# A change to a kernel

A Trainium2 kernel in Tile. Each change is traced through the code before it is run; then its result is given, and at the end why.

## The inputs

From the reference program:

~~~python
D_MODEL = 2048
BATCH = 1
SEQ = 256
DEPTH = 1
DEC_BATCH = 8
DEC_SEQ = 8
PAST_LEN = 2048
PAGE_SIZE = 128
META_TOKENS = 16
D_INNER = 2 * D_MODEL
SSD_HEAD_DIM = 64
SSD_HEADS = D_INNER // SSD_HEAD_DIM
SSD_STATE = 128
SSD_GROUPS = 8
SSD_CONV_W = 4
SSD_CHUNK = 128
SSD_CONV_DIM = D_INNER + 2 * SSD_GROUPS * SSD_STATE
SC_WIDTH = D_MODEL
SC_CONV_W = 3
PROJ_COLS = D_INNER + SSD_CONV_DIM + SSD_HEADS + 4 * SC_WIDTH + 2 * D_MODEL
EPS = 1e-6
kernel_name = "hybrid_ssd_shortconv_gated_decode_step"
_drawn_inputs = setup_inputs
def setup_inputs(seed: int = 0) -> dict:
    key = jax.random.key(seed)
    ks = jax.random.split(key, 24)
    f32 = jnp.float32
    nrm = lambda k, shp, s: jax.random.normal(k, shp, f32) * s
    dt0 = jnp.exp(jax.random.uniform(ks[10], (DEPTH, SSD_HEADS), f32,
                                     np.log(1e-3).astype(np.float32), np.log(1e-1).astype(np.float32)))
    dt_bias = dt0 + jnp.log(-jnp.expm1(-dt0))
    return {
        "x_prompt": nrm(ks[0], (BATCH, SEQ, D_MODEL), 1.0),
        "x_sample": nrm(ks[1], (DEC_BATCH, DEC_SEQ, D_MODEL), 1.0),
        "state_ssd_conv": nrm(ks[2], (DEPTH, DEC_BATCH, SSD_CONV_W - 1, SSD_CONV_DIM), 1.0),
        "state_ssm": nrm(ks[3], (DEPTH, DEC_BATCH, SSD_HEADS, SSD_HEAD_DIM, SSD_STATE), 0.5),
        "state_sconv": nrm(ks[4], (DEPTH, DEC_BATCH, SC_CONV_W - 1, SC_WIDTH), 1.0),
        "meta_tokens": nrm(ks[5], (META_TOKENS, D_MODEL), 1.0),
        "norm_w": 1.0 + nrm(ks[6], (DEPTH, D_MODEL), 0.02),
        "w_in": nrm(ks[7], (DEPTH, D_MODEL, PROJ_COLS), D_MODEL ** -0.5),
        "ssd_conv_w": nrm(ks[8], (DEPTH, SSD_CONV_W, SSD_CONV_DIM), SSD_CONV_W ** -0.5),
        "ssd_conv_b": nrm(ks[9], (DEPTH, SSD_CONV_DIM), 0.02),
        "dt_bias": dt_bias,
        "a_log": jnp.log(jax.random.uniform(ks[11], (DEPTH, SSD_HEADS), f32, 1.0, 16.0)),
        "d_skip": 1.0 + nrm(ks[12], (DEPTH, SSD_HEADS), 0.1),
        "ssd_norm_w": 1.0 + nrm(ks[13], (DEPTH, D_INNER), 0.02),
        "w_ssd_out": nrm(ks[14], (DEPTH, D_INNER, D_MODEL), D_INNER ** -0.5),
        "sconv_w": nrm(ks[15], (DEPTH, SC_CONV_W, SC_WIDTH), SC_CONV_W ** -0.5),
        "w_sconv_out": nrm(ks[16], (DEPTH, SC_WIDTH, D_MODEL), SC_WIDTH ** -0.5),
        "w_o": nrm(ks[17], (DEPTH, D_MODEL, D_MODEL), D_MODEL ** -0.5),
        "final_norm_w": 1.0 + nrm(ks[18], (D_MODEL,), 0.02),
    }
def setup_inputs(seed=0):
    import zlib
    import numpy as np
    out = dict(_drawn_inputs(seed))
    spreads = {}
    factors = {}
    for name, (base, spread) in spreads.items():
        noise = np.random.default_rng([zlib.crc32(name.encode()), seed]).standard_normal(out[name].shape)
        drawn = base * np.exp(spread * noise) if base else spread * noise
        out[name] = __import__('jax').numpy.asarray(drawn.astype(out[name].dtype))
    for name, factor in factors.items():
        out[name] = (out[name] * factor).astype(out[name].dtype)
    return out
~~~

## The kernel

This version passes the check below. Parts that the changes do not touch are left out, as marked.

~~~python
from contextlib import ExitStack
import concourse.bass as bass
import concourse.tile as tile
from concourse import mybir
from concourse._compat import with_exitstack
F32 = mybir.dt.float32
F32R = mybir.dt.float32r
AF = mybir.ActivationFunctionType
ALU = mybir.AluOpType
PSUM = bass.MemoryType.PSUM
P = 128
T = 336
META = 16
TV = T - META
DM = 2048
KT = DM // P
NB = 8
NG = 8
# ... lines 19 to 27 stand in the diff
    return ap.bitcast(F32)
def bc(ap, shape):
    return ap.to_broadcast(shape)
@with_exitstack
def tile_hybrid_step(ctx, tc, xT, w1, w2, wdt, wso, wsc, wo, cmask, vec, hvec, convst, sconvst, h0T,
                     yT, convo, ssmp, ssms, sconvo):
    nc = tc.nc
    mult, add, sub = ALU.mult, ALU.add, ALU.subtract
    keep = ctx.enter_context(tc.tile_pool(name="keep", bufs=1))
    wp = ctx.enter_context(tc.tile_pool(name="wp", bufs=3))
    ps = ctx.enter_context(tc.tile_pool(name="ps", bufs=2, space=PSUM))
    dr = ctx.enter_context(tc.tile_pool(name="dr", bufs=1, space=bass.MemoryType.DRAM))
    mb_d = dr.tile([KT, P, TV], F32, name="mb_d")
    sg_d = dr.tile([KT, P, TV], F32, name="sg_d")
    V = keep.tile([P, V_ALL], F32, name="V")
    CR = keep.tile([P, C_ALL], F32R, name="CR")
    HV = keep.tile([NH, 2], F32, name="HV")
# ... lines 45 to 62 stand in the diff
    m1R, m1qR, onesR = CR[:, C_M1:C_M1 + P], CR[:80, C_M1Q:C_M1Q + 80], CR[:, C_ONE:C_ONE + P]
    uR, uqR = CR[:, C_U:C_U + P], CR[:80, C_UQ:C_UQ + 80]
# ... lines 65 to 72 stand in the diff
        raw = wp.tile([P, 1024], F32, name="wraw")
        nc.sync.dma_start(raw[:, :n], src)
        hi = wp.tile([P, 1024], F32R, name="whi")
        nc.scalar.activation(hi[:, :n], raw[:, :n], AF.Copy)
        lo = wp.tile([P, 1024], F32R, name="wlo")
        nc.vector.tensor_tensor(lo[:, :n], raw[:, :n], fb(hi[:, :n]), sub)
        return hi, lo
    def mm(out, hi, lo, xh, xl, base, nk, k0, first, last, m=P):
        for k in range(nk):
            w = hi[:, base + k * m:base + k * m + m]
            nc.tensor.matmul(out, w, xh(k0 + k), start=first and k == 0, stop=False)
            nc.tensor.matmul(out, w, xl(k0 + k), start=False, stop=False)
        for k in range(nk):
            w = lo[:, base + k * m:base + k * m + m]
            nc.tensor.matmul(out, w, xh(k0 + k), start=False, stop=last and k == nk - 1)
    def unit(src, xh, xl, n):
        pt = ps.tile([P, 512], F32, name="pj")
        for half in range(2):
            hi, lo = wblk(src[:, half * 1024:half * 1024 + 1024])
            mm(pt[:, :n], hi, lo, xh, xl, 0, 8, half * 8, half == 0, half == 1)
        return pt[:, :n]
    def proj(src, t0):
        return unit(src, lambda k: hhi[:, k, t0:T], lambda k: hlo[:, k, t0:T], T - t0)
    def rstd(pool, sums, t0, inv, eps):
        spans = [(a, min(a + P, T - t0)) for a in range(0, T - t0, P)]
        pt_ = ps.tile([P, 512], F32, name="ms")
        for c, (a, b) in enumerate(spans):
            for i, sq in enumerate(sums):
                nc.tensor.matmul(pt_[:b - a, c:c + 1], sq[:, a:b], ones[:, 0:1],
                                 start=i == 0, stop=i == len(sums) - 1)
        m = pool.tile([P, 3], F32, name="rs_m", bufs=1)
        r = pool.tile([P, 3], F32, name="rs_r", bufs=1)
        n = spans[-1][1] - spans[-1][0]
# ... lines 106 to 137 stand in the diff
            nc.vector.tensor_tensor(ups[:, :, 2:10], c_s[:, 258:].rearrange("p (b t) -> p b t", t=8),
                                    ph[:, 258:].rearrange("p (b t) -> p b t", t=8), mult)
            nc.gpsimd.tensor_copy(ups[:, :, 0:2], SCS[:, j, 1:9, :])
            nc.gpsimd.tensor_copy(SCS[:, j, 0, :], up[:, 256:258])
            nc.gpsimd.tensor_copy(SCS[:, j, 1:9, :], ups[:, :, 8:10])
            uc = pa.tile([P, 336], F32, name="uc")
# ... lines 144 to 154 stand in the diff
                                    th[:, 256:].rearrange("p (b t) -> p b t", t=8),
                                    uc[:, 256:336].rearrange("p (b t) -> p b t", t=10)[:, :, 2:10], mult)
# ... lines 157 to 162 stand in the diff
            nc.scalar.activation(th, pg, AF.Tanh, scale=0.5)
# ... lines 164 to 245 stand in the diff
    def hv(ap, g):
        return ap[:, 8 * g:8 * g + 8].unsqueeze(2)
    with tc.tile_pool(name="pb", bufs=2) as pb:
        pads = [pb.tile([P, 363], F32, name=f"pad{i}", bufs=1) for i in range(2)]
# ... lines 250 to 255 stand in the diff
            npad[0] += 1
            smp = pad[:, 275:363].rearrange("p (b t) -> p b t", t=11)
            nc.scalar.activation(pad[:, 3 + t0:275], pp[:, :272 - t0], AF.Copy)
            nc.scalar.activation(smp[:, :, 3:11], pp[:, 272 - t0:].rearrange("p (b t) -> p b t", t=8), AF.Copy)
            nc.gpsimd.tensor_copy(smp[:, :, 0:3], CS[:, j, 1:9, :])
            nc.gpsimd.tensor_copy(CS[:, j, 0, :], pad[:, 272:275])
            nc.gpsimd.tensor_copy(CS[:, j, 1:9, :], smp[:, :, 8:11])
            i0 = META if t0 else 0
            acc = pb.tile([P, 360], F32, name="cacc")
            nc.scalar.activation(acc[:, i0:], pad[:, i0:360], AF.Identity, bias=col(V_CB, j), scale=col(V_CW, 4 * j))
            for k in range(1, 4):
                nc.vector.scalar_tensor_tensor(acc[:, i0:], pad[:, i0 + k:360 + k], col(V_CW, 4 * j + k),
                                               acc[:, i0:], mult, add)
            th = pb.tile([P, 360], F32, name="cth", bufs=1)
            nc.scalar.activation(th[:, i0:], acc[:, i0:], AF.Tanh)
            nc.vector.scalar_tensor_tensor(out[:, i0:272], th[:, i0:272], 1.0, acc[:, i0:272], add, mult)
            nc.vector.scalar_tensor_tensor(
# ... lines 273 to 350 stand in the diff
                        h = 2 * t + q
                        nc.tensor.matmul(yb[q * HP:(q + 1) * HP, t * n:t * n + n],
                                         xdt[:n, h * HP:(h + 1) * HP],
# ... lines 354 to 441 stand in the diff
                    m = 2 * mp + i
                    pp = ps.tile([P, 512], F32, name="pj")
                    mm(pp[:, :TV], hi, lo, lambda k: yh[:, k, :], lambda k: yl[:, k, :], 512 * i, 4, 0, True, True)
                    if g == 0:
# ... lines 446 to 492 stand in the diff
    i = np.arange(P)
    c[:, C_ID:C_ID + P] = np.eye(P)
    c[:, C_U:C_U + P] = i[:, None] <= i[None]
    c[:, C_M1:C_M1 + P] = i[:, None] > i[None]
    q = np.arange(80)
    seg = np.where(q < 16, 0, 1 + (q - 16) // 8)
    same = seg[:, None] == seg[None]
    c[:80, C_UQ:C_UQ + 80] = (q[:, None] <= q[None]) & same
    c[:80, C_M1Q:C_M1Q + 80] = (q[:, None] > q[None]) & same
    c[:, C_ONE:C_ONE + P] = 1
    b, r, t = i // 32, i % 32 // 8, i % 8
    for kind, pick in enumerate((r % 2 == 0, r % 2 == 1, r < 2, r >= 2)):
# ... lines 505 to 511 stand in the diff
def _arrays(i):
    import numpy as np
    i = {k: np.asarray(v) for k, v in i.items()}
    f = np.ascontiguousarray
    x = np.concatenate([i["meta_tokens"], i["x_prompt"][0], i["x_sample"].reshape(64, DM)], 0)
    w = i["w_in"][0]
    def ptiles(v):
        return v.reshape(-1, P).T
# ... lines 520 to 522 left out
    vec = np.concatenate([
# ... lines 524 to 557 left out
def kernel(**inputs):
# ... lines 559 to 567 left out
    ssmp = r["ssmp"].transpose(0, 2, 1).reshape(1, 1, NH, HP, P)
# ... lines 569 to 572 left out
~~~

## The check

Each version is built for the chip and then run in the instruction-level simulator with its race detector on. The run must end, and the outputs must be finite and agree with the reference within bounds. A version can fail by a data race, a semaphore race, a deadlock, NaN or inf, wrong values, a read of memory that it has not written, or a refusal by the build. The simulator fills memory that was never written with NaN and refuses most reads of bytes that still belong to an earlier tile. Tile gives a tile its slot at its first write; tiles of one tag take their slots in the order in which the code first writes them, while other ready work may be reordered; a deadlock over slots is found when the kernel is built.

## Change 1, to the kernel above

~~~diff
--- before.py
+++ after.py
@@ -19,9 +19,10 @@
 NH = 64
 HP = 64
 EPS = 1e-6
+NSTEP = 25
 C_ID, C_U, C_M1, C_UQ, C_M1Q, C_ONE = 0, 128, 256, 384, 464, 544
-C_SX, C_SY, C_SEG = 672, 1696, 1728
-C_ALL = 1736
+C_SX, C_SE, C_SY, C_SEG = 672, 1696, 1824, 1904
+C_ALL = 1912
 V_CW, V_CB, V_NW, V_SNW, V_SCW, V_FW, V_D = 0, 192, 240, 256, 288, 336, 352
 V_ALL = 384
 def fb(ap):
@@ -45,18 +46,11 @@
     CS = keep.tile([P, 48, 9, 3], F32, name="CS")
     SCS = keep.tile([P, KT, 9, 2], F32, name="SCS")
     ya = keep.tile([P, KT, T], F32, name="ya")
-    hhi = keep.tile([P, KT, T], F32R, name="hhi", tag="bighi")
-    hlo = keep.tile([P, KT, T], F32R, name="hlo", tag="biglo")
+    hhi = keep.tile([P, KT, T], F32R, name="hhi")
+    hlo = keep.tile([P, KT, T], F32R, name="hlo")
+    nc.sync.dma_start(V, vec)
     for q in range(4):
         nc.sync.dma_start(ya[:, 4 * q:4 * q + 4, :], xT[:, 4 * q:4 * q + 4, :])
-    with tc.tile_pool(name="p0", bufs=1) as p0:
-        craw = p0.tile([P, C_ALL], F32, name="craw")
-        nc.sync.dma_start(craw, cmask)
-        nc.vector.tensor_copy(CR, craw)
-    nc.sync.dma_start(V, vec)
-    nc.sync.dma_start(HV, hvec)
-    nc.sync.dma_start(SCS, sconvst)
-    nc.sync.dma_start(CS, convst)
     CM = fb(CR)
     ident = CM[:, C_ID:C_ID + P]
     ones = CM[:, C_ONE:C_ONE + P]
@@ -65,8 +59,8 @@
     U, UQ = CM[:, C_U:C_U + P], CM[:80, C_UQ:C_UQ + 80]
     mhalf = keep.tile([P, 1], F32, name="mhalf")
     nc.vector.memset(mhalf, -0.5)
-    nc.vector.tensor_scalar(V[:, V_CW:V_CW + 240], V[:, V_CW:V_CW + 240], 0.5, None, mult)
-    nc.vector.tensor_scalar(V[:, V_SCW:V_SCW + 48], V[:, V_SCW:V_SCW + 48], 0.5, None, mult)
+    nc.gpsimd.tensor_scalar(V[:, V_CW:V_CW + 240], V[:, V_CW:V_CW + 240], 0.5, None, mult)
+    nc.gpsimd.tensor_scalar(V[:, V_SCW:V_SCW + 48], V[:, V_SCW:V_SCW + 48], 0.5, None, mult)
     def col(base, i):
         return V[:, base + i:base + i + 1]
     def wblk(src, n=1024):
@@ -106,32 +100,70 @@
         for q, k in ((slice(0, 2), P), (slice(2, 3), n)):
             nc.vector.tensor_scalar(m[:k, q], pt_[:k, q], inv, eps, mult, add)
             nc.gpsimd.tensor_tensor(r[:k, q], m[:k, q], bc(mhalf[:k], [k, q.stop - q.start]), ALU.pow)
+        yield
         pb_ = ps.tile([P, 512], F32, name="ms")
         for c, (a, b) in enumerate(spans):
             dg = pool.tile([P, P], F32, name="rs_d", tag="cbm", bufs=2)
             nc.vector.tensor_scalar(dg[:b - a, :b - a], ident[:b - a, :b - a], r[:b - a, c:c + 1], None, mult)
             nc.tensor.matmul(pb_[:, a:b], ones[:b - a, :], dg[:b - a, :b - a], start=True, stop=True)
+        yield
         return pb_[:, :T - t0]
+    def run(gen):
+        while True:
+            try:
+                next(gen)
+            except StopIteration as e:
+                return e.value
+    lah = keep.tile([P, 3, NH], F32R, name="lah")
+    lal = keep.tile([P, 3, NH], F32R, name="lal")
+    dtt = keep.tile([P, 3, NH], F32, name="dtt")
+    tet = keep.tile([P, 3, NH], F32, name="tet")
+    eat = keep.tile([P, 3, NH], F32, name="eat")
+    eaY = keep.tile([P, NH], F32, name="eaY")
+    cdec = keep.tile([P, 3, NH], F32, name="cdec")
+    decS = keep.tile([P, NB, NH], F32, name="decS")
+    CH = ((0, P), (P, P), (2 * P, 80))
     with tc.tile_pool(name="pa", bufs=2) as pa:
+        uhi = pa.tile([P, KT, T], F32R, name="uhi", tag="vhi", bufs=1)
+        ulo = pa.tile([P, KT, T], F32R, name="ulo", tag="vlo", bufs=1)
+        for k in range(KT):
+            nc.scalar.activation(uhi[:, k, :], ya[:, k, :], AF.Copy, scale=col(V_NW, k))
+            nc.vector.scalar_tensor_tensor(ulo[:, k, :], ya[:, k, :], col(V_NW, k), fb(uhi[:, k, :]), mult, sub)
+        def uproj(src, t0):
+            return unit(src, lambda k: uhi[:, k, t0:T], lambda k: ulo[:, k, t0:T], T - t0)
+        pc0 = uproj(w2[16], 14)
+        ph0 = uproj(w2[32], 14)
         sacc = pa.tile([P, T], F32, name="sacc", bufs=1)
         for k in range(KT):
             sq = pa.tile([P, T], F32, name="sq") if k else sacc
             nc.scalar.activation(sq, ya[:, k, :], AF.Square)
             if k:
-                nc.vector.tensor_tensor(sacc, sacc, sq, add)
-        rs = rstd(pa, [sacc], 0, 1.0 / DM, EPS)
+                nc.gpsimd.tensor_tensor(sacc, sacc, sq, add)
+        for o in range(0, C_ALL, C_ALL // 2):
+            craw = wp.tile([P, 1024], F32, name="craw", tag="wraw")
+            nc.sync.dma_start(craw[:, :C_ALL // 2], cmask[:, o:o + C_ALL // 2])
+            nc.vector.tensor_copy(CR[:, o:o + C_ALL // 2], craw[:, :C_ALL // 2])
+        nc.sync.dma_start(SCS, sconvst)
+        nc.sync.dma_start(HV, hvec)
+        nc.sync.dma_start(CS, convst)
+        rs = run(rstd(pa, [sacc], 0, 1.0 / DM, EPS))
+        rsb = pa.tile([P, T], F32, name="rsb", bufs=1)
+        nc.scalar.activation(rsb, rs, AF.Copy)
+        rs2 = pa.tile([P, T], F32, name="rs2", bufs=1)
+        nc.vector.tensor_tensor(rs2, rsb, rs, mult)
         for k in range(KT):
             hf = pa.tile([P, T], F32, name="hf")
-            nc.vector.scalar_tensor_tensor(hf, ya[:, k, :], col(V_NW, k), rs, mult, mult)
+            nc.vector.scalar_tensor_tensor(hf, ya[:, k, :], col(V_NW, k), rsb, mult, mult)
             nc.scalar.activation(hhi[:, k, :], hf, AF.Copy)
             nc.vector.tensor_tensor(hlo[:, k, :], hf, fb(hhi[:, k, :]), sub)
-        vhi = pa.tile([P, KT, TV], F32R, name="vhi", bufs=1)
-        vlo = pa.tile([P, KT, TV], F32R, name="vlo", bufs=1)
         for j in range(KT):
-            pc = proj(w2[16 + j], 14)
+            pr = proj if j else uproj
+            pc = proj(w2[16 + j], 14) if j else pc0
             c_s = pa.tile([P, T - 14], F32, name="c_s")
             nc.scalar.activation(c_s, pc, AF.Copy)
-            ph = proj(w2[32 + j], 14)
+            ph = proj(w2[32 + j], 14) if j else ph0
+            if j == 0:
+                nc.vector.tensor_tensor(c_s, c_s, rs2[:, 14:], mult)
             up = pa.tile([P, 338], F32, name="up")
             ups = up[:, 258:338].rearrange("p (b t) -> p b t", t=10)
             nc.vector.tensor_tensor(up[:, :258], c_s[:, :258], ph[:, :258], mult)
@@ -144,11 +176,19 @@
             nc.vector.tensor_scalar(uc, up[:, 0:336], col(V_SCW, 3 * j), None, mult)
             nc.vector.scalar_tensor_tensor(uc, up[:, 1:337], col(V_SCW, 3 * j + 1), uc, mult, add)
             nc.vector.scalar_tensor_tensor(uc, up[:, 2:338], col(V_SCW, 3 * j + 2), uc, mult, add)
-            pz = proj(w2[48 + j], META)
+            pz = pr(w2[48 + j], META)
             th = pa.tile([P, TV], F32, name="thz")
+            if j == 0:
+                zf = pa.tile([P, TV], F32, name="zf", bufs=1)
+                nc.vector.tensor_tensor(zf, pz, rsb[:, META:], mult)
+                pz = zf
             nc.scalar.activation(th, pz, AF.Tanh, scale=0.5)
             nc.vector.scalar_tensor_tensor(th, th, 1.0, pz, add, mult)
-            pb = proj(w2[j], META)
+            pb = pr(w2[j], META)
+            if j == 0:
+                nc.vector.tensor_tensor(th, th, rsb[:, META:], mult)
+                vhi = pa.tile([P, KT, TV], F32R, name="vhi", bufs=1)
+                vlo = pa.tile([P, KT, TV], F32R, name="vlo", bufs=1)
             nc.vector.tensor_tensor(th, th, pb, mult)
             nc.vector.tensor_tensor(th[:, :256], th[:, :256], uc[:, :256], mult)
             nc.vector.tensor_tensor(th[:, 256:].rearrange("p (b t) -> p b t", t=8),
@@ -157,6 +197,77 @@
             nc.scalar.activation(vhi[:, j, :], th, AF.Copy)
             nc.vector.tensor_tensor(vlo[:, j, :], th, fb(vhi[:, j, :]), sub)
         nc.sync.dma_start(sconvo, SCS)
+        def tables(pt):
+            hi, lo = wblk(wdt)
+            pd = ps.tile([P, 512], F32, name="pj")
+            mm(pd[:NH, :T], hi, lo, lambda k: hhi[:, k, :], lambda k: hlo[:, k, :], 0, 16, 0, True, True, m=NH)
+            yield
+            x = pt.tile([NH, T], F32, name="x", bufs=1)
+            nc.vector.tensor_scalar(x, pd[:NH, :T], HV[:, 0:1], None, add)
+            na = pt.tile([NH, 1], F32, name="na", bufs=1)
+            nc.scalar.activation(na, HV[:, 1:2], AF.Exp)
+            ax = pt.tile([NH, T], F32, name="ax", bufs=1)
+            nc.vector.tensor_scalar(ax, x, -1.0, None, mult)
+            nc.vector.tensor_tensor(ax, ax, x, ALU.min)
+            e = pt.tile([NH, T], F32, name="e", bufs=1)
+            nc.scalar.activation(e, ax, AF.Exp)
+            d = pt.tile([NH, T], F32, name="d", bufs=1)
+            nc.vector.tensor_scalar(d, e, 2.0, None, add)
+            nc.vector.reciprocal(d, d)
+            s = pt.tile([NH, T], F32, name="s", bufs=1)
+            nc.vector.tensor_tensor(s, e, d, mult)
+            s2 = pt.tile([NH, T], F32, name="s2", bufs=1)
+            nc.vector.tensor_tensor(s2, s, s, mult)
+            acc = pt.tile([NH, T], F32, name="acc", bufs=1)
+            nc.vector.tensor_scalar(acc, s2, 2.0 / 17.0, None, mult)
+            for n in (15, 13, 11, 9, 7, 5, 3):
+                nc.vector.scalar_tensor_tensor(acc, acc, 2.0 / n, s2, add, mult)
+            nc.vector.scalar_tensor_tensor(acc, acc, 2.0, s, add, mult)
+            dt = pt.tile([NH, T], F32, name="dt", bufs=1)
+            nc.vector.scalar_tensor_tensor(dt, x, 0.0, acc, ALU.max, add)
+            la = pt.tile([NH, T], F32, name="la", bufs=1)
+            nc.vector.tensor_scalar(la, dt, na, -1.0, mult, mult)
+            nc.vector.memset(fb(lah), 0.0)
+            nc.vector.memset(fb(lal), 0.0)
+            yield
+            yield
+            for c, (t0, n) in enumerate(CH):
+                pp = ps.tile([P, 512], F32, name="ms")
+                nc.tensor.transpose(pp[:n, 0:NH], dt[:, t0:t0 + n], ident[:NH, :NH])
+                nc.tensor.transpose(pp[:n, NH:2 * NH], la[:, t0:t0 + n], ident[:NH, :NH])
+                nc.vector.tensor_copy(dtt[:n, c, :], pp[:n, 0:NH])
+                laf = pt.tile([P, NH], F32, name="laf")
+                nc.vector.tensor_copy(laf[:n], pp[:n, NH:2 * NH])
+                nc.vector.tensor_copy(lah[:n, c, :], laf[:n])
+                nc.vector.tensor_tensor(lal[:n, c, :], laf[:n], fb(lah[:n, c, :]), sub)
+                yield
+                pe = ps.tile([P, 512], F32, name="ms")
+                m1_, u_ = (m1R, uR) if c < 2 else (m1qR, uqR)
+                for o, mk in ((0, m1_), (NH, u_)):
+                    nc.tensor.matmul(pe[:n, o:o + NH], mk, lah[:n, c, :], start=True, stop=False)
+                    nc.tensor.matmul(pe[:n, o:o + NH], mk, lal[:n, c, :], start=False, stop=True)
+                nc.scalar.activation(tet[:n, c, :], pe[:n, 0:NH], AF.Exp)
+                nc.scalar.activation(eat[:n, c, :], pe[:n, NH:2 * NH], AF.Exp)
+                if c:
+                    r = P if c == 1 else 16
+                    pc = ps.tile([P, 512], F32, name="ms")
+                    nc.tensor.matmul(pc[:, :NH], onesR[:r, :], lah[:r, c, :], start=True, stop=False)
+                    nc.tensor.matmul(pc[:, :NH], onesR[:r, :], lal[:r, c, :], start=False, stop=True)
+                    nc.scalar.activation(cdec[:, c, :], pc[:, :NH], AF.Exp)
+                yield
+            seg = CM[:80, C_SEG:C_SEG + NB].unsqueeze(2)
+            pc = ps.tile([P, 512], F32, name="ms")
+            for i, l in enumerate((lah, lal)):
+                rr = pt.tile([80, NB, NH], F32R, name=f"rr{i}", bufs=1)
+                nc.gpsimd.tensor_tensor(rr, bc(seg, [80, NB, NH]),
+                                        bc(fb(l[:80, 2, :]).unsqueeze(1), [80, NB, NH]), mult)
+                nc.tensor.matmul(pc, onesR[:80, :], rr.rearrange("p b h -> p (b h)"), start=i == 0, stop=i == 1)
+            nc.scalar.activation(decS.rearrange("p b h -> p (b h)"), pc, AF.Exp)
+            pc = ps.tile([P, 512], F32, name="ms")
+            nc.tensor.matmul(pc[:, 0:NH], CM[:80, C_SE:C_SE + P], eat[:80, 2, :], start=True, stop=True)
+            nc.vector.tensor_copy(eaY, pc[:, 0:NH])
+            yield
+        tab = tables(pa)
         for m in range(KT):
             pg = proj(w2[80 + m], META)
             th = pa.tile([P, TV], F32, name="thg")
@@ -164,82 +275,9 @@
             py = unit(wsc[m], lambda k: vhi[:, k, :], lambda k: vlo[:, k, :], TV)
             nc.vector.scalar_tensor_tensor(th, th, 1.0, py, add, mult)
             nc.sync.dma_start(mb_d[m], th)
-    lah = keep.tile([P, 3, NH], F32R, name="lah")
-    lal = keep.tile([P, 3, NH], F32R, name="lal")
-    dtt = keep.tile([P, 3, NH], F32, name="dtt")
-    tet = keep.tile([P, 3, NH], F32, name="tet")
-    eat = keep.tile([P, 3, NH], F32, name="eat")
-    eaS = keep.tile([P, 2, NH], F32, name="eaS")
-    cdec = keep.tile([P, 3, NH], F32, name="cdec")
-    decS = keep.tile([P, NB, NH], F32, name="decS")
-    with tc.tile_pool(name="pt", bufs=1) as pt:
-        hi, lo = wblk(wdt)
-        pd = ps.tile([P, 512], F32, name="pj")
-        mm(pd[:NH, :T], hi, lo, lambda k: hhi[:, k, :], lambda k: hlo[:, k, :], 0, 16, 0, True, True, m=NH)
-        x = pt.tile([NH, T], F32, name="x")
-        nc.vector.tensor_scalar(x, pd[:NH, :T], HV[:, 0:1], None, add)
-        na = pt.tile([NH, 1], F32, name="na")
-        nc.scalar.activation(na, HV[:, 1:2], AF.Exp)
-        ax = pt.tile([NH, T], F32, name="ax")
-        nc.vector.tensor_scalar(ax, x, -1.0, None, mult)
-        nc.vector.tensor_tensor(ax, ax, x, ALU.min)
-        e = pt.tile([NH, T], F32, name="e")
-        nc.scalar.activation(e, ax, AF.Exp)
-        d = pt.tile([NH, T], F32, name="d")
-        nc.vector.tensor_scalar(d, e, 2.0, None, add)
-        nc.vector.reciprocal(d, d)
-        s = pt.tile([NH, T], F32, name="s")
-        nc.vector.tensor_tensor(s, e, d, mult)
-        s2 = pt.tile([NH, T], F32, name="s2")
-        nc.vector.tensor_tensor(s2, s, s, mult)
-        acc = pt.tile([NH, T], F32, name="acc")
-        nc.vector.tensor_scalar(acc, s2, 2.0 / 17.0, None, mult)
-        for n in (15, 13, 11, 9, 7, 5, 3):
-            nc.vector.scalar_tensor_tensor(acc, acc, 2.0 / n, s2, add, mult)
-        nc.vector.scalar_tensor_tensor(acc, acc, 2.0, s, add, mult)
-        dt = pt.tile([NH, T], F32, name="dt")
-        nc.vector.scalar_tensor_tensor(dt, x, 0.0, acc, ALU.max, add)
-        la = pt.tile([NH, T], F32, name="la")
-        nc.vector.tensor_scalar(la, dt, na, -1.0, mult, mult)
-        CH = ((0, P), (P, P), (2 * P, 80))
-        nc.vector.memset(fb(lah), 0.0)
-        nc.vector.memset(fb(lal), 0.0)
-        for c, (t0, n) in enumerate(CH):
-            pp = ps.tile([P, 512], F32, name="ms")
-            nc.tensor.transpose(pp[:n, 0:NH], dt[:, t0:t0 + n], ident[:NH, :NH])
-            nc.tensor.transpose(pp[:n, NH:2 * NH], la[:, t0:t0 + n], ident[:NH, :NH])
-            nc.vector.tensor_copy(dtt[:n, c, :], pp[:n, 0:NH])
-            laf = pt.tile([P, NH], F32, name="laf")
-            nc.vector.tensor_copy(laf[:n], pp[:n, NH:2 * NH])
-            nc.vector.tensor_copy(lah[:n, c, :], laf[:n])
-            nc.vector.tensor_tensor(lal[:n, c, :], laf[:n], fb(lah[:n, c, :]), sub)
-            pe = ps.tile([P, 512], F32, name="ms")
-            m1_, u_ = (m1R, uR) if c < 2 else (m1qR, uqR)
-            for o, mk in ((0, m1_), (NH, u_)):
-                nc.tensor.matmul(pe[:n, o:o + NH], mk, lah[:n, c, :], start=True, stop=False)
-                nc.tensor.matmul(pe[:n, o:o + NH], mk, lal[:n, c, :], start=False, stop=True)
-            nc.scalar.activation(tet[:n, c, :], pe[:n, 0:NH], AF.Exp)
-            nc.scalar.activation(eat[:n, c, :], pe[:n, NH:2 * NH], AF.Exp)
-            if c:
-                r = P if c == 1 else 16
-                pc = ps.tile([P, 512], F32, name="ms")
-                nc.tensor.matmul(pc[:, :NH], onesR[:r, :], lah[:r, c, :], start=True, stop=False)
-                nc.tensor.matmul(pc[:, :NH], onesR[:r, :], lal[:r, c, :], start=False, stop=True)
-                nc.scalar.activation(cdec[:, c, :], pc[:, :NH], AF.Exp)
-        seg = CM[:80, C_SEG:C_SEG + NB].unsqueeze(2)
-        pc = ps.tile([P, 512], F32, name="ms")
-        for i, l in enumerate((lah, lal)):
-            rr = pt.tile([80, NB, NH], F32R, name=f"rr{i}")
-            nc.gpsimd.tensor_tensor(rr, bc(seg, [80, NB, NH]),
-                                    bc(fb(l[:80, 2, :]).unsqueeze(1), [80, NB, NH]), mult)
-            nc.tensor.matmul(pc, onesR[:80, :], rr.rearrange("p b h -> p (b h)"), start=i == 0, stop=i == 1)
-        nc.scalar.activation(decS.rearrange("p b h -> p (b h)"), pc, AF.Exp)
-        for u in range(2):
-            pc = ps.tile([P, 512], F32, name="ms")
-            for i in range(2):
-                nc.tensor.matmul(pc[:, 0:NH], CM[:80, C_SX + (2 * i + u) * P:C_SX + (2 * i + u + 1) * P],
-                                 eat[:80, 2, :], start=i == 0, stop=i == 1)
-            nc.vector.tensor_copy(eaS[:, u, :], pc[:, 0:NH])
+            next(tab, None)
+        for _ in tab:
+            pass
     def sel(kind, u):
         o = C_SX + (2 * kind + u) * P
         return CR[:80, o:o + P]
@@ -250,6 +288,9 @@
         for pd_ in pads:
             nc.vector.memset(pd_[:, 0:3], 0.0)
         npad = [0]
+        CZ = pb.tile([P, 288], F32, name="CZ", bufs=1)
+        nc.gpsimd.memset(CZ, 0.0)
+        czs = CZ[:, 0:256].rearrange("p (q w) -> p q w", w=64)
         def conv_tile(src, j, t0, out):
             pp = proj(src, t0)
             pad = pads[npad[0] % 2]
@@ -273,78 +314,110 @@
                 out[:, 272:].rearrange("p (b t) -> p b t", t=8),
                 th[:, 272:360].rearrange("p (b t) -> p b t", t=11)[:, :, 3:11], 1.0,
                 acc[:, 272:360].rearrange("p (b t) -> p b t", t=11)[:, :, 3:11], add, mult)
-        def proj_group(g):
-            BT = pb.tile([P, T], F32, name="BT")
+        def conv_units(g, st):
+            BT = st["BT"] = pb.tile([P, T], F32, name="BT")
             conv_tile(w1[64 + g], 32 + g, 0, BT)
-            CT = pb.tile([P, T + 24], F32, name="CT")
-            conv_tile(w1[72 + g], 40 + g, 12, CT[:, :T])
+            yield
+            CT = st["CT"] = pb.tile([P, T], F32, name="CT")
+            conv_tile(w1[72 + g], 40 + g, 12, CT)
             nc.gpsimd.memset(CT[:, 0:META], 0.0)
-            nc.gpsimd.memset(CT[:, T:], 0.0)
-            xs = pb.tile([P, 4, T], F32, name="xs")
+            yield
+            xs = st["xs"] = pb.tile([P, 4, T], F32, name="xs")
             for t in range(4):
                 conv_tile(w1[32 + 4 * g + t], 4 * g + t, 0, xs[:, t, :])
-            zs = []
+                yield
+        def z_units(g, st):
+            st["zs"] = []
             for t in range(4):
                 pz = proj(w1[4 * g + t], META)
                 z = pb.tile([P, TV], F32, name="zs", bufs=5)
                 nc.scalar.activation(z, pz, AF.Tanh, scale=0.5)
                 nc.vector.scalar_tensor_tensor(z, z, 1.0, pz, add, mult)
-                zs.append(z)
-            return BT, CT, xs, zs
+                st["zs"].append(z)
+                yield
         def big(tag, bufs, dt=F32):
             return pb.tile([P, 512], dt, name=tag, bufs=bufs)
-        def ssd(g, BT, CT, xs, zs):
+        def split(ap, w=HP):
+            return ap.rearrange("p (h e) -> p h e", e=w)
+        def ssd(g, st):
+            BT, CT, xs = st["BT"], st["CT"], st["xs"]
+            for s_ in range(2):
+                nc.gpsimd.tensor_copy(czs[:, :, 40 * s_:40 * s_ + 8],
+                                      CT[:, 272:336].rearrange("p (q w) -> p q w", w=16)[:, :, 8 * s_:8 * s_ + 8])
+            nc.gpsimd.tensor_copy(CZ[:, 272:288], CT[:, 256:272])
             h0, h0t = [], []
             for u in range(4):
-                h = pb.tile([P, 2, 512], F32, name="h0", bufs=3)
+                h = pb.tile([P, 2, 512], F32, name="h0", bufs=4)
                 nc.sync.dma_start(h, h0T[g, :, 2 * u:2 * u + 2, :])
                 h0 += [h[:, 0, :], h[:, 1, :]]
                 h0t.append(h)
             ys = [pb.tile([P, TV], F32, name="ys", bufs=4) for _ in range(4)]
             hst = None
             for c, (t0, n) in enumerate(CH):
-                def transp(src, cols, rows, w):
-                    pp = ps.tile([P, 512], F32, name="ms")
-                    for t in range(w):
-                        nc.tensor.transpose(pp[:rows, t * P:t * P + P], cols(src[t]), ident)
-                    return pp
-                xl = [xs[:, t, :] for t in range(4)]
-                pp = transp(xl, lambda a: a[:, t0:t0 + n], n, 4)
+                um, mk = (U, m1R) if c < 2 else (UQ, m1qR)
+                r = n if c < 2 else 16
+                def rmul(hh):
+                    out = []
+                    for l in (lah, lal):
+                        R = big("R", 3, F32R)
+                        h1 = 8 * g + 4 * hh
+                        nc.gpsimd.tensor_tensor(split(R[:n, :4 * n], n), bc(um.unsqueeze(1), [n, 4, n]),
+                                                bc(fb(l[:n, c, h1:h1 + 4]).unsqueeze(2), [n, 4, n]), mult)
+                        out.append(R)
+                    return out
+                def segw(Rs):
+                    pg = ps.tile([P, 512], F32, name="sg")
+                    for i, R in enumerate(Rs):
+                        nc.tensor.matmul(pg[:n, :4 * n], mk, R[:n, :4 * n], start=i == 0, stop=i == 1)
+                    w = big("W", 2)
+                    nc.scalar.activation(w[:n, :4 * n], pg[:n, :4 * n], AF.Exp)
+                    nc.vector.tensor_tensor(split(w[:n, :4 * n], n), split(w[:n, :4 * n], n),
+                                            bc(cbm[:n, :n].unsqueeze(1), [n, 4, n]), mult)
+                    return w
+                Rs = rmul(0)
+                pp = ps.tile([P, 512], F32, name="ms")
+                for t in range(4):
+                    nc.tensor.transpose(pp[:n, t * P:t * P + P], xs[:, t, t0:t0 + n], ident)
                 xdt = big("xdt", 2)
-                nc.vector.tensor_tensor(xdt[:n].rearrange("p (h e) -> p h e", e=HP),
-                                        pp[:n].rearrange("p (h e) -> p h e", e=HP),
-                                        bc(hv(dtt[:n, c, :], g), [n, 8, HP]), mult)
-                r = n if c < 2 else 16
-                xe = big("xe", 2)
-                nc.gpsimd.tensor_tensor(xe[:n].rearrange("p (h e) -> p h e", e=HP),
-                                        xdt[:n].rearrange("p (h e) -> p h e", e=HP),
-                                        bc(hv(tet[:n, c, :], g), [n, 8, HP]), mult)
+                nc.vector.tensor_tensor(split(xdt[:n]), split(pp[:n]), bc(hv(dtt[:n, c, :], g), [n, 8, HP]), mult)
                 pq = ps.tile([P, 512], F32, name="ms")
                 nc.tensor.transpose(pq[:n, 0:P], BT[:, t0:t0 + n], ident)
                 nc.tensor.matmul(pq[:n, P:P + n], BT[:, t0:t0 + n], CT[:, t0:t0 + n], start=True, stop=True)
                 bt = pb.tile([P, P], F32, name="bt")
                 nc.scalar.activation(bt[:n], pq[:n, 0:P], AF.Copy)
                 cbm = pb.tile([P, P], F32, name="cbm")
-                um = U if c < 2 else UQ
                 nc.vector.tensor_tensor(cbm[:n, :n], pq[:n, P:P + n], um, mult)
-                W = []
-                for hh in range(2):
-                    pg = ps.tile([P, 512], F32, name="sg")
-                    for i, l in enumerate((lah, lal)):
-                        R = big("R", 3, F32R)
-                        h1 = 8 * g + 4 * hh
-                        nc.gpsimd.tensor_tensor(
-                            R[:n, :4 * n].rearrange("p (h e) -> p h e", e=n),
-                            bc(um.unsqueeze(1), [n, 4, n]),
-                            bc(fb(l[:n, c, h1:h1 + 4]).unsqueeze(2), [n, 4, n]), mult)
-                        nc.tensor.matmul(pg[:n, :4 * n], (m1R if c < 2 else m1qR), R[:n, :4 * n],
-                                         start=i == 0, stop=i == 1)
-                    w = big("W", 2)
-                    nc.scalar.activation(w[:n, :4 * n], pg[:n, :4 * n], AF.Exp)
-                    nc.vector.tensor_tensor(w[:n, :4 * n].rearrange("p (h e) -> p h e", e=n),
-                                            w[:n, :4 * n].rearrange("p (h e) -> p h e", e=n),
-                                            bc(cbm[:n, :n].unsqueeze(1), [n, 4, n]), mult)
-                    W.append(w)
+                yield
+                W = [segw(Rs)]
+                Rs = rmul(1)
+                xe = big("xe", 2)
+                nc.gpsimd.tensor_tensor(split(xe[:n]), split(xdt[:n]), bc(hv(tet[:n, c, :], g), [n, 8, HP]), mult)
+                yield
+                W.append(segw(Rs))
+                def yoff(pp, tab):
+                    yo = big("yo", 1)
+                    nc.vector.tensor_tensor(split(yo), split(pp), bc(hv(tab, g), [P, 8, HP]), mult)
+                    return yo
+                def yadd(yo, one):
+                    for t in range(4):
+                        nc.tensor.matmul(yb[:, t * n:t * n + n], yo[:, t * P:t * P + P], one,
+                                         start=False, stop=t == 3)
+                if c == 1:
+                    pp = ps.tile([P, 512], F32, name="ms")
+                    nc.tensor.matmul(pp, CT[:, t0:t0 + n], hst, start=True, stop=True)
+                    yo = yoff(pp, eat[:, c, :])
+                if c == 2:
+                    pp = ps.tile([P, 512], F32, name="ms")
+                    for s_ in range(2):
+                        for q in range(4):
+                            nc.tensor.matmul(pp[32 * q:32 * q + 32], CZ[:, 64 * q + 32 * s_:64 * q + 32 * s_ + 32],
+                                             h0[2 * q + s_], start=s_ == 0, stop=s_ == 1 and q > 0)
+                    nc.tensor.matmul(pp[0:32], CZ[:, 256:288], hst, start=False, stop=True)
+                    yo = yoff(pp, eaY)
+                    for b in range(NB):
+                        nc.gpsimd.tensor_tensor(split(h0[b]), split(h0[b]),
+                                                bc(hv(decS[:, b, :], g), [P, 8, HP]), mult)
+                yield
                 yb = ps.tile([P, 512], F32, name="yb")
                 for t in range(4):
                     for q in range(2):
@@ -354,88 +427,70 @@
                                          W[h // 4][:n, (h % 4) * n:(h % 4) * n + n],
                                          start=t == 0, stop=t == 3 and c == 0)
                 if c:
-                    pp = ps.tile([P, 512], F32, name="ms")
-                    nc.tensor.matmul(pp[:r], CT[:, t0:t0 + r], hst, start=True, stop=True)
-                    yo = big("yo", 2)
-                    nc.vector.tensor_tensor(yo[:r].rearrange("p (h e) -> p h e", e=HP),
-                                            pp[:r].rearrange("p (h e) -> p h e", e=HP),
-                                            bc(hv(eat[:r, c, :], g), [r, 8, HP]), mult)
-                    for t in range(4):
-                        nc.tensor.matmul(yb[:, t * n:t * n + r], yo[:r, t * P:t * P + P], ident[:r, :r],
-                                         start=False, stop=t == 3 and c == 1)
+                    yadd(yo, ident if c == 1 else CM[:, C_SY:C_SY + 80])
+                yield
+                hn = big("hst", 2)
+                if c:
+                    nc.gpsimd.tensor_tensor(split(hn), split(hst), bc(hv(cdec[:, c, :], g), [P, 8, HP]), mult)
+                pst = ps.tile([P, 512], F32, name="sg")
+                nc.tensor.matmul(pst, bt[:r], xe[:r], start=True, stop=True)
+                if c == 0:
+                    nc.scalar.activation(hn, pst, AF.Copy)
+                else:
+                    nc.vector.tensor_tensor(hn, hn, pst, add)
+                hst = hn
                 if c == 2:
-                    for u in range(2):
-                        pp = ps.tile([P, 512], F32, name="ms")
-                        for b in range(4):
-                            s0 = 272 + 32 * u + 8 * b
-                            nc.tensor.matmul(pp[32 * b:32 * b + 32], CT[:, s0:s0 + 32], h0[4 * u + b], start=True, stop=True)
-                        yo = big("yo", 2)
-                        nc.vector.tensor_tensor(yo.rearrange("p (h e) -> p h e", e=HP),
-                                                pp.rearrange("p (h e) -> p h e", e=HP),
-                                                bc(hv(eaS[:, u, :], g), [P, 8, HP]), mult)
-                        for t in range(4):
-                            nc.tensor.matmul(yb[:, t * n + 16 + 32 * u:t * n + 48 + 32 * u],
-                                             yo[:, t * P:t * P + P], CM[:, C_SY:C_SY + 32],
-                                             start=False, stop=t == 3 and u == 1)
+                    nc.sync.dma_start(ssmp[g], hst)
                 i0 = META if c == 0 else 0
                 for t in range(4):
                     nc.vector.scalar_tensor_tensor(ys[t][:, t0 + i0 - META:t0 + n - META],
                                                    xs[:, t, t0 + i0:t0 + n], col(V_D, 4 * g + t),
                                                    yb[:, t * n + i0:t * n + n], mult, add)
-                pst = ps.tile([P, 512], F32, name="sg")
-                nc.tensor.matmul(pst, bt[:r], xe[:r], start=True, stop=True)
-                hn = big("hst", 2)
-                if c == 0:
-                    nc.scalar.activation(hn, pst, AF.Copy)
-                else:
-                    nc.gpsimd.tensor_tensor(hn.rearrange("p (h e) -> p h e", e=HP),
-                                            hst.rearrange("p (h e) -> p h e", e=HP),
-                                            bc(hv(cdec[:, c, :], g), [P, 8, HP]), mult)
-                    nc.vector.tensor_tensor(hn, hn, pst, add)
-                hst = hn
-                if c == 2:
-                    nc.sync.dma_start(ssmp[g], hst)
+                if c < 2:
+                    yield
             xeh, xel = big("R", 3, F32R), big("R", 3, F32R)
             nc.scalar.activation(xeh[:80], xe[:80], AF.Copy)
             nc.vector.tensor_tensor(xel[:80], xe[:80], fb(xeh[:80]), sub)
             bhh = pb.tile([P, 2, P], F32R, name="bhh", bufs=1)
             nc.scalar.activation(bhh[:80, 0, :], bt[:80], AF.Copy)
             nc.vector.tensor_tensor(bhh[:80, 1, :], bt[:80], fb(bhh[:80, 0, :]), sub)
+            zs = st["zs"]
+            for t in range(4):
+                nc.vector.tensor_tensor(ys[t], ys[t], zs[t], mult)
+                nc.scalar.activation(zs[t], ys[t], AF.Square)
+                if t:
+                    nc.gpsimd.tensor_tensor(zs[0], zs[0], zs[t], add)
+            yield
             for u in range(2):
-                for b in range(4):
-                    nc.gpsimd.tensor_tensor(h0[4 * u + b].rearrange("p (h e) -> p h e", e=HP),
-                                            h0[4 * u + b].rearrange("p (h e) -> p h e", e=HP),
-                                            bc(hv(decS[:, 4 * u + b, :], g), [P, 8, HP]), mult)
                 pp = ps.tile([P, 512], F32, name="ms")
                 nc.tensor.matmul(pp, sel(0, u), xeh[:80], start=True, stop=False)
                 nc.tensor.matmul(pp, sel(1, u), xel[:80], start=False, stop=True)
-                xh = big("R", 3, F32R)
+                xh = big("xdt", 2, F32R)
                 nc.scalar.activation(xh, pp, AF.Copy)
                 pq = ps.tile([P, 512], F32, name="ms")
                 nc.tensor.matmul(pq[:, 0:P], sel(2, u), bhh[:80, 0, :], start=True, stop=False)
                 nc.tensor.matmul(pq[:, 0:P], sel(3, u), bhh[:80, 1, :], start=False, stop=True)
-                bh = pb.tile([P, P], F32R, name="bh")
+                bh = pb.tile([P, P], F32R, name="bh", bufs=1)
                 nc.scalar.activation(bh, pq[:, 0:P], AF.Copy)
+                yield
                 for b in range(4):
                     pst = ps.tile([P, 512], F32, name="sg")
                     nc.tensor.matmul(pst, bh[32 * b:32 * b + 32, :], xh[32 * b:32 * b + 32, :], start=True, stop=True)
                     nc.vector.tensor_tensor(h0[4 * u + b], h0[4 * u + b], pst, add)
                     if b % 2:
                         nc.sync.dma_start(ssms[g, :, 4 * u + b - 1:4 * u + b + 1, :], h0t[2 * u + b // 2])
-            for t in range(4):
-                nc.vector.tensor_tensor(ys[t], ys[t], zs[t], mult)
-                nc.scalar.activation(zs[t], ys[t], AF.Square)
-                if t:
-                    nc.gpsimd.tensor_tensor(zs[0], zs[0], zs[t], add)
-            rs = rstd(pb, [zs[0]], META, 1.0 / 512, 4.0 * EPS)
+                        yield
+            rs = yield from rstd(pb, [zs[0]], META, 1.0 / 512, 4.0 * EPS)
             yh = pb.tile([P, 4, TV], F32R, name="yh", bufs=1)
             yl = pb.tile([P, 4, TV], F32R, name="yl", bufs=1)
             for t in range(4):
                 nc.vector.scalar_tensor_tensor(ys[t], ys[t], col(V_SNW, 4 * g + t), rs, mult, mult)
                 nc.scalar.activation(yh[:, t, :], ys[t], AF.Copy)
                 nc.vector.tensor_tensor(yl[:, t, :], ys[t], fb(yh[:, t, :]), sub)
-            return yh, yl
-        def outproj(g, yh, yl):
+            st["y"] = (yh, yl)
+            yield
+        def out_units(g, st):
+            yh, yl = st["y"]
             for mp in range(8):
                 hi, lo = wblk(wso[g, mp])
                 for i in range(2):
@@ -446,47 +501,84 @@
                         nc.scalar.activation(ya[:, m, :TV], pp[:, :TV], AF.Copy)
                     else:
                         nc.vector.tensor_tensor(ya[:, m, :TV], ya[:, m, :TV], pp[:, :TV], add)
-        pend = None
+                yield
+        def gate_units(m0, m1):
+            for m in range(m0, m1):
+                pg = proj(w2[64 + m], META)
+                th = pb.tile([P, TV], F32, name="zs", bufs=5)
+                nc.scalar.activation(th, pg, AF.Tanh, scale=0.5)
+                if m < KT // 2:
+                    nc.sync.dma_start(sg_d[m], th)
+                else:
+                    merge(m, th)
+                yield
+        def merge(m, th):
+            mt = pb.tile([P, TV], F32, name="ys", bufs=4)
+            nc.sync.dma_start(mt, mb_d[m])
+            nc.vector.scalar_tensor_tensor(th, th, 1.0, ya[:, m, :TV], add, mult)
+            nc.vector.tensor_tensor(ya[:, m, :TV], th, mt, add)
+        def weave(units, steps, lead, n):
+            done = 0
+            for i, _ in enumerate(units):
+                if i < lead:
+                    continue
+                want = (i + 1 - lead) * NSTEP / max(n - lead, 1)
+                while done < want and next(steps, "end") != "end":
+                    done += 1
+            for _ in steps:
+                pass
+        from itertools import chain
+        S = [{} for _ in range(NG)]
+        for _ in conv_units(0, S[0]):
+            pass
         for g in range(NG):
-            pg = proj_group(g)
-            yy = ssd(g, *pg)
-            if pend is not None:
-                outproj(g - 1, *pend)
-            pend = yy
+            parts = [z_units(g, S[g])]
+            n = 4
+            if g:
+                parts.append(out_units(g - 1, S[g - 1]))
+                n += 8
+            if g < NG - 1:
+                parts.append(conv_units(g + 1, S[g + 1]))
+                n += 6
+            else:
+                parts.append(gate_units(0, 8))
+                n += 8
+            weave(chain(*parts), ssd(g, S[g]), 1, n)
         nc.sync.dma_start(convo, CS)
+        for mp, _ in enumerate(out_units(NG - 1, S[NG - 1])):
+            if mp < 4:
+                for m in (2 * mp, 2 * mp + 1):
+                    th = pb.tile([P, TV], F32, name="zs", bufs=5)
+                    nc.sync.dma_start(th, sg_d[m])
+                    merge(m, th)
+        for _ in gate_units(8, KT):
+            pass
+    with tc.tile_pool(name="pc", bufs=3) as pc_:
         for m in range(KT):
-            pg = proj(w2[64 + m], META)
-            th = pb.tile([P, TV], F32, name="zs", bufs=5)
-            nc.scalar.activation(th, pg, AF.Tanh, scale=0.5)
-            nc.sync.dma_start(sg_d[m], th)
-        outproj(NG - 1, *pend)
-    with tc.tile_pool(name="pc", bufs=3) as pc_:
-        mhi = keep.tile([P, KT, T], F32R, name="mhi", tag="bighi")
-        mlo = keep.tile([P, KT, T], F32R, name="mlo", tag="biglo")
-        for m in range(KT):
-            sg = pc_.tile([P, TV], F32, name="sgt")
-            nc.sync.dma_start(sg, sg_d[m])
-            mbt = pc_.tile([P, TV], F32, name="mbt")
-            nc.sync.dma_start(mbt, mb_d[m])
-            nc.vector.scalar_tensor_tensor(sg, sg, 1.0, ya[:, m, :TV], add, mult)
-            nc.vector.tensor_tensor(sg, sg, mbt, add)
-            nc.scalar.activation(mhi[:, m, :TV], sg, AF.Copy)
-            nc.vector.tensor_tensor(mlo[:, m, :TV], sg, fb(mhi[:, m, :TV]), sub)
+            nc.scalar.activation(hhi[:, m, :TV], ya[:, m, :TV], AF.Copy)
+            nc.vector.tensor_tensor(hlo[:, m, :TV], ya[:, m, :TV], fb(hhi[:, m, :TV]), sub)
         sacc = pc_.tile([P, TV], F32, name="sacc", bufs=1)
         for m in range(KT):
             xr = pc_.tile([P, TV], F32, name="xr")
             nc.sync.dma_start(xr, xT[:, m, META:])
-            po = unit(wo[m], lambda k: mhi[:, k, :TV], lambda k: mlo[:, k, :TV], TV)
+            po = unit(wo[m], lambda k: hhi[:, k, :TV], lambda k: hlo[:, k, :TV], TV)
             nc.vector.scalar_tensor_tensor(ya[:, m, :TV], po, 0.5, xr, mult, add)
             sq = pc_.tile([P, TV], F32, name="sqf") if m else sacc
             nc.scalar.activation(sq, ya[:, m, :TV], AF.Square)
             if m:
                 nc.gpsimd.tensor_tensor(sacc, sacc, sq, add)
-        rs = rstd(pc_, [sacc], META, 1.0 / DM, EPS)
-        for q in range(4):
-            for m in range(4 * q, 4 * q + 4):
-                nc.vector.scalar_tensor_tensor(ya[:, m, :TV], ya[:, m, :TV], col(V_FW, m), rs, mult, mult)
-            nc.sync.dma_start(yT[:, 4 * q:4 * q + 4, :], ya[:, 4 * q:4 * q + 4, :TV])
+        rs = run(rstd(pc_, [sacc], META, 1.0 / DM, EPS))
+        rsb = pc_.tile([P, TV], F32, name="rsb", bufs=1)
+        nc.scalar.activation(rsb, rs, AF.Copy)
+        for q in range(8):
+            for m in (2 * q, 2 * q + 1):
+                if q % 3 == 2:
+                    fx = pc_.tile([P, TV], F32, name="fx")
+                    nc.scalar.activation(fx, ya[:, m, :TV], AF.Copy, scale=col(V_FW, m))
+                    nc.gpsimd.tensor_tensor(ya[:, m, :TV], fx, rsb, mult)
+                else:
+                    nc.vector.scalar_tensor_tensor(ya[:, m, :TV], ya[:, m, :TV], col(V_FW, m), rs, mult, mult)
+            nc.sync.dma_start(yT[:, 2 * q:2 * q + 2, :], ya[:, 2 * q:2 * q + 2, :TV])
 def _constants():
     import numpy as np
     c = np.zeros((P, C_ALL), np.float32)
@@ -505,7 +597,10 @@
         for u in range(2):
             o = C_SX + (2 * kind + u) * P
             c[(16 + 32 * u + 8 * b + t)[pick], o + i[pick]] = 1
-    c[i[r == 0], C_SY + (8 * b + t)[r == 0]] = 1
+    to = np.where(r < 2, 16 + 16 * b + 8 * r + t, i - 16)
+    ok = (r < 2) | (b == 0)
+    c[to[ok], C_SE + i[ok]] = 1
+    c[i[ok], C_SY + to[ok]] = 1
     for s in range(NB):
         c[16 + 8 * s:24 + 8 * s, C_SEG + s] = 1
     return c
~~~

### Trace

1. The hunks, in order.
- Constants: C_SE 1696..1823, C_SY 1824..1903, C_SEG 1904..1911, C_ALL 1912; NSTEP 25.
- Prologue: hhi, hlo lose their tags; loads of CR, HV, SCS, CS move into pa; the V scalings move to GpSimd.
- rstd becomes a generator; lah..decS and eaY are declared earlier.
- Pool pa: uhi, ulo (tags vhi, vlo, bufs 1); pc0, ph0 take "pj" early; craw uses tag wraw; rsb, rs2; j=0 scales late; tables() runs in pa.
- Pool pb: CZ; CT width T; h0 bufs 4; yo bufs 1; xh in tag xdt; new y-offset matmuls in "ms" and "yb"; weave, merge, gate_units.
- Pool pc: hhi, hlo rewritten; rsb, fx; eight stores. Host masks C_SE, C_SY.

2. Do pc0 and ph0 lock "pj" (bufs 2)? pc0 is freed by `activation(c_s, pc, AF.Copy)`, ph0 by the `up` products, which need rs2. rs comes from "ms", sacc and CR. CR needs two craw tiles in wraw (3 slots); the four earlier raws are released by whi and wlo copies, whose slots are released by the pc0 and ph0 matmuls. Nothing in that chain needs a third pj slot. craw is 956 columns of 1024, and 2×956 = 1912. CR's first reader is rstd, after the copies.

3. Tags vhi and vlo: `vhi[:, 0, :]` is first written after `pb = pr(w2[0], META)`, the last reader of uhi. pz at j=0 takes pc0's freed slot and is read by zf; pb takes ph0's. No cycle forms. Values at j=0: c·h carries rs², taken from `rs2[:, 14:]` (322 wide); z carries rsb through zf; b carries rsb through th. This matches `proj` on normalised input. V_NW 240..255 lies outside the halved ranges 0..239 and 288..335.

4. tables yields 1+2+6+1 = 10 times over 16 trips of m. pd is held across one yield: trip 1 writes pg in the other slot, Tanh frees it, py reuses it, and x then frees pd. The GpSimd operands here are all SBUF.

5. The new offset at c=2. czs[q, 40s..40s+7] is CZ column 64q+40s, holding sample 2q+s (CT column 272+16q+8s). The s=0 window starts at 64q, so the sample lands on rows 32q+0..7; the s=1 window starts at 64q+32, so it lands on rows 32q+8..15. `CZ[:, 256:288]` is zero on 256..271 and holds CT 256..271 on 272..287, giving rows 16..31 of quadrant 0. The mask: r<2 gives to = 16+16b+8r+t, which for b=3, r=1, t=7 is 79; b=0, r≥2 gives i−16 = 0..15. All 80 columns are covered, and eaY uses the same map. Each quadrant gets one start, at s=0; the Trainium skill, PSUM — Partial Sum Buffer, states that groups in different quadrants of a bank are independent. Rows outside ok hold exact zeros. The decS scaling of h0 is traced after these reads. h0 bufs 4 holds all four tiles. yb keeps start at t=0 for both 64-row halves, and yadd covers the written columns t·n..t·n+n.

6. Count of yields in ssd: c=0 and c=1 give 5 each, c=2 gives 4, the zs block 1 (the 15th), the u loop 2×3, rstd 2, the last 1: total 24. NSTEP 25 exceeds it by one, which only runs the generator to its end.

7. Is zs complete when ssd reads `zs[t]`, on the 15th next? For g=0, n=10: want = i·25/9. i=3 (fourth z) gives 8.3; i=5 gives 13.9, so done 14; i=6 reaches step 15. For n=18, step 15 needs i·25/17 > 14, so i=10. For g=7, n=20, i·25/19 > 14 gives i=11. All four z exist by then.

8. Slots under weaving. BT, CT, xs have bufs 2: groups g and g+1. For g=0, xs(1) is written at i=6 into the second slot. yh (bufs 1): ssd(g) writes it at step 24, needing want > 23: i=16 for n=18, i=18 for n=20; out_units(g−1) ends at i=11. zs (bufs 5): z(g+1) follows all of ssd(g). At g=7, gate tiles are i=12..19. Gate 0 takes the fifth slot. Step 15 (i=11) ends zs[1..3]; zs[0] lasts to step 22. Gates m<8 are freed by their own store, so slots return. rs_d shares "cbm" after the last segw. xh in "xdt" (2048 bytes in both dtypes) follows the yb matmuls. Tag R: two tiles per rmul, released by segw; xeh and xel live together in 3 slots. "ms": pp is read before each yield; rstd holds pt_ until m, and pb_ until step 24. yb is held over one yield alone.

9. DRAM and ya. sg_d[0..7] is stored in the g=7 weave and loaded after. merge(m) for m=2mp, 2mp+1 runs after out_units has added group 7 to those m; m≥8 merges after the loop ends. mb_d has all 16 entries written in pa. Both are pool tiles, so the loads are ordered behind the stores. mt in "ys" follows step 24, when ys[0..3] end. ya is overwritten by g=0 at the g=1 weave, after all x reads. hhi is rewritten after gate_units(8, 16), its last readers, on `:TV`, the range `unit` reads.

10. Space per partition, against about 212,992 usable (the Trainium skill, SBUF — State Buffer). keep: V 1536, CR 7648, HV 32, CS 5184, SCS 1152, ya, hhi, hlo 64,512, mhalf 32, six [3,64] tables 4608, eaY 256, decS 2048: 87,008. wp: 3×3×4096 = 36,864. Remainder: 89,120.
- pa: vhi, vlo 43,008; sacc, sq, rsb, rs2, hf 7×1344 = 9408; c_s, up, uc about 8050; thz, zf, thg 6400; cbm 1024; eight table tiles 10,752; rr 4096; laf and small tiles 608. About 83,400; it fits.
- pb at 32-byte padding: pads 2944, CZ 1152, cacc 2880, cth 1440, BT 2688, CT 2688, xs 10,752, zs 6400, h0 16,384, ys 5120, R 6144, W 4096, xdt 4096, xe 4096, yo 2048, hst 4096, bt 1024, cbm 1024, bhh 1024, bh 512, yh, yl 10,240, rs_m, rs_r 64: 90,912.

11. pb exceeds the remainder: 87,008+36,864+90,912 = 214,784, which is 1,792 over 212,992. Does this agree with the passing code? Its pb has no CZ (−1152), CT 2×1440 (+192), h0 3 slots (−4096), yo 2 (+2048), bh 2 (+512): 88,416. Its keep has CR 6944 (−704) and eaS 512 (+256): 86,560. The total is 211,840, under the limit by 1,152. The change adds 2,944 bytes to a margin of 1,152. The limit is stated only approximately. Slots are given at first write, but h0, zs, ys, xs, yh all fill under weaving; whether unfilled slots are reserved is not stated in the Trainium skill. Possibly unfilled slots at the peak: none evident.

12. PSUM stays at pj, ms, sg, yb × 2 = 8 banks. In pool pc, GpSimd reads rsb (SBUF), not rs.

13. Weighing. Slots, reads and values close in steps 2–9. The one fault is space: by the byte count the pb phase needs 214,784 against about 212,992, while the passing version fits at 211,840. A refusal would come at build, before anything else. If the true limit is a little above 214,784, the kernel should pass; the riskiest access is then `zs[t]` at step 15, closed by the weave count. The forecast is a refusal for SBUF space.

Verdict before the run: the build refuses it (chance of passing: 42 in 100).

### Result

The version was refused by the build.

~~~text
ValueError: Not enough space for pool "pb" with 88.78125 kb per partition, max_allocated=0 in MemoryType.SB. There was 86.875 kb per partition left
  Pool allocated at kernel.py:286
  line 657, in kernel: nc = _build([(n, a.shape) for n, a in arrays.items()])
  line 651, in _build: tile_hybrid_step(tc, *args)
~~~

## Trying a fix

Steps 10 and 11 found it: pool "pb" asks for 90,912 bytes, the message's 88.78125 kb, but 86.875 kb, or 88,960, are left. A repair must free 1,952; `xe` needs only one 2,048-byte slot, because its readers precede the next `xe`.

~~~diff
--- before.py
+++ after.py
@@ -391,5 +391,5 @@
                 W = [segw(Rs)]
                 Rs = rmul(1)
-                xe = big("xe", 2)
+                xe = big("xe", 1)
                 nc.gpsimd.tensor_tensor(split(xe[:n]), split(xdt[:n]), bc(hv(tet[:n, c, :], g), [n, 8, HP]), mult)
                 yield
~~~

The pool falls to 88,864 bytes, 96 under what is left. The next `xe` write waits for the `pst` matmul of the chunk before, or for the `xeh` and `xel` copies of the group before; all are traced earlier and need nothing from the new tile, so no cycle forms. Pool "pc" is smaller. The remaining risk is a fault that the refusal hid in the woven slots or the new `CZ` windows; recounting found none. Chance of passing: 86 in 100.

The patched version passed the check.

The run confirms that one `xe` slot brings pool "pb" under what was left, and that no second fault stood behind the refusal; the patched version was not run on a chip. The patch cures the fault. It gives up the overlap that a second `xe` slot allowed across chunks and groups, and keeps the whole change. Only 96 bytes per partition remain, so later growth beyond that would need another cut.

## Why change 1 failed

The rule comes from the message: a pool's full size, each tag's padded slot times its `bufs`, must fit in what the open pools leave. `xe` had two slots before the change as well. What protected the pool then was the smaller sum of `keep` and `pb`: step 11's growth of 2,944 bytes was still missing.

On a chip. The build refuses this version, so no program exists and nothing reaches a chip.

The trace in hindsight. Steps 10 and 11 decided it; the pb sum of 90,912 was exact.

False figures:
- Step 10, "Remainder: 89,120": it is 88,960.
- Step 10, "eight table tiles 10,752": there are nine (x, ax, e, d, s, s2, acc, dt, la), 12,096 bytes. pa is then about 84,700 and still fits.
- Step 11, "1,792 over": it is 1,952.
- Step 11, "under the limit by 1,152": likely 992, on a limit of 212,832, which `keep`, `wp` and the space left imply.

All but the tile count rested on the approximate 212,992; the printed lines do not explain the gap of 160 bytes. The result settles both doubts: the limit is below 214,784, and the pool is refused at its full size with `max_allocated=0`, so unfilled slots count. The patched version's pass bears out that the slots and reads of steps 2 to 9 close.

To carry over. When a change raises `bufs`, adds a tile or widens a tile in any pool of a kernel close to the SBUF limit, add up every tag's padded slot times `bufs` over all pools open together. Compare the growth with the passing version's margin, since the build charges the whole pool when it is allocated.
